# A change to a kernel

A Trainium2 kernel in Tile for eight cores. Each change is traced through the code before it is run; then its result is given, and at the end why.

## The inputs

From the reference program:

~~~python
D_MODEL = 2048
BATCH = 1
SEQ = 256
DEPTH = 1
CHUNK = 64
N_META = 16
LEFT_PAD = CHUNK - N_META
Q_BLOCK = 128
MLA_HEADS = 16
Q_LORA = 512
KV_LORA = 512
QK_NOPE = 128
QK_ROPE = 64
V_HEAD = 128
MLA_WIDTH = MLA_HEADS * V_HEAD
MLA_SCALE = (QK_NOPE + QK_ROPE) ** -0.5
RET_HEADS = 8
RET_DK = 256
RET_DV = 256
RET_WIDTH = RET_HEADS * RET_DV
ROPE_BASE = 10000.0
IN_SIZES = (Q_LORA, KV_LORA, QK_ROPE, RET_HEADS * RET_DK, RET_HEADS * RET_DK, RET_WIDTH, RET_WIDTH, D_MODEL, D_MODEL)
IN_WIDTH = sum(IN_SIZES)
N_GROUPS = 4
EXPERTS_PER_GROUP = 8
N_EXPERTS = N_GROUPS * EXPERTS_PER_GROUP
TOP_K = 2
D_FF_EXPERT = 512
MOE_BLOCK = 128
ALPHA = (2.0 * DEPTH) ** 0.25
BETA = (8.0 * DEPTH) ** -0.25
LN_EPS = 1e-5
kernel_name = 'hybrid_mla_retention_hmoe_deepnorm'
_drawn_inputs = setup_float32
def setup_float32(seed: int = 0) -> dict:
    key = jax.random.key(0)
    ks = jax.random.split(key, 24)
    f32 = jnp.float32
    def nrm(k, shape, scale):
        return jax.random.normal(k, shape, f32) * scale
    return {
        'x': nrm(ks[0], (BATCH, SEQ, D_MODEL), 1.0),
        'meta': nrm(ks[1], (N_META, D_MODEL), 1.0),
        'ln_in_g': 1.0 + nrm(ks[2], (D_MODEL,), 0.02),
        'ln_in_b': nrm(ks[3], (D_MODEL,), 0.02),
        'w_in': nrm(ks[4], (DEPTH, D_MODEL, IN_WIDTH), D_MODEL ** -0.5),
        'w_uq': nrm(ks[5], (DEPTH, Q_LORA, MLA_HEADS * (QK_NOPE + QK_ROPE)), Q_LORA ** -0.5),
        'w_ukv': nrm(ks[6], (DEPTH, KV_LORA, MLA_HEADS * (QK_NOPE + V_HEAD)), KV_LORA ** -0.5),
        'cq_g': 1.0 + nrm(ks[7], (DEPTH, Q_LORA), 0.02),
        'ckv_g': 1.0 + nrm(ks[8], (DEPTH, KV_LORA), 0.02),
        'ret_gn_g': 1.0 + nrm(ks[9], (DEPTH, RET_WIDTH), 0.02),
        'w_pa': nrm(ks[10], (DEPTH, MLA_WIDTH, D_MODEL), BETA * MLA_WIDTH ** -0.5),
        'w_pb': nrm(ks[11], (DEPTH, RET_WIDTH, D_MODEL), BETA * RET_WIDTH ** -0.5),
        'w_out': nrm(ks[12], (DEPTH, D_MODEL, D_MODEL), BETA * D_MODEL ** -0.5),
        'ln1_g': 1.0 + nrm(ks[13], (DEPTH, D_MODEL), 0.02),
        'ln1_b': nrm(ks[14], (DEPTH, D_MODEL), 0.02),
        'w_group': nrm(ks[15], (DEPTH, D_MODEL, N_GROUPS), D_MODEL ** -0.5),
        'b_group': nrm(ks[16], (DEPTH, N_GROUPS), 0.01),
        'w_expert': nrm(ks[17], (DEPTH, D_MODEL, N_EXPERTS), D_MODEL ** -0.5),
        'b_expert': nrm(ks[18], (DEPTH, N_EXPERTS), 0.01),
        'w1': nrm(ks[19], (DEPTH, N_EXPERTS, D_MODEL, D_FF_EXPERT), D_MODEL ** -0.5),
        'w3': nrm(ks[20], (DEPTH, N_EXPERTS, D_MODEL, D_FF_EXPERT), D_MODEL ** -0.5),
        'w2': nrm(ks[21], (DEPTH, N_EXPERTS, D_FF_EXPERT, D_MODEL), BETA * D_FF_EXPERT ** -0.5),
        'ln2_g': 1.0 + nrm(ks[22], (DEPTH, D_MODEL), 0.02),
        'ln2_b': nrm(ks[23], (DEPTH, D_MODEL), 0.02),
    }
def setup_float32(seed=0):
    import zlib
    import numpy as np
    out = dict(_drawn_inputs(seed))
    spreads = {}
    factors = {'w_uq': 2.671,
     'cq_g': 8.0,
     'ckv_g': 8.0,
     'ret_gn_g': 32.166,
     'b_expert': 16.603,
     'ln2_g': 22.495,
     'ln2_b': 22.981,
     'b_group': 40.806}
    for name, (base, spread) in spreads.items():
        noise = np.random.default_rng([zlib.crc32(name.encode()), seed]).standard_normal(out[name].shape)
        drawn = base * np.exp(spread * noise) if base else spread * noise
        out[name] = __import__('jax').numpy.asarray(drawn.astype(out[name].dtype))
    for name, factor in factors.items():
        out[name] = (out[name] * factor).astype(out[name].dtype)
    return out
def setup_inputs():
    return {k: jnp.asarray(v).astype(jnp.bfloat16) for k, v in setup_float32(0).items()}
~~~

## The kernel

This version passes the check below. Parts that the changes do not touch are left out, as marked.

~~~python
import numpy as np
import ml_dtypes
import concourse.bass as bass
import concourse.tile as tile
from concourse import mybir
from concourse.kernels.custom_comms.mesh import (
    tile_mesh_allgather_device,
    tile_mesh_alltoall_device,
)
F32 = mybir.dt.float32
BF16 = mybir.dt.bfloat16
H16 = mybir.dt.float16
U32 = mybir.dt.uint32
ALU = mybir.AluOpType
ACT = mybir.ActivationFunctionType
AX = mybir.AxisListType
NC = 8
GROUPS = [list(range(NC))]
D = 2048
KT = 16
NX = 256
NM = 16
NT = NX + NM
EPS = 1e-5
ALPHA = 2.0 ** 0.25
MLA_SCALE = 192.0 ** -0.5
CAP = 64
ARENA = 190 * 1024
DEPTH_Q = 4
PAYF = NT // 2 + 4
O_RQ = 1088
O_RK = O_RQ + 2048
O_RV = O_RK + 2048
O_RG = O_RV + 2048
O_GA = O_RG + 2048
O_GB = O_GA + 2048
def input_shard_spec():
    ax = ("core_a", "core_b", "hbm")
    return {
        "w_uq": (None, None, ax),
        "w_ukv": (None, None, ax),
        "w_pa": (None, None, ax),
        "w_pb": (None, None, ax),
        "w_out": (None, ax, None),
        "ret_gn_g": (None, ax),
        "w1": (None, ax, None, None),
        "w3": (None, ax, None, None),
        "w2": (None, ax, None, None),
    }
def _positions():
    pos = np.zeros(NT)
    pos[:NX] = NM + np.arange(NX)
    pos[NX:] = np.arange(NM)
    return pos
def _rope(dim):
    inv = 10000.0 ** (-np.arange(0, dim, 2, dtype=np.float64) / dim)
    ang = inv[:, None] * _positions()[None, :]
    return np.cos(ang), np.sin(ang)
def _consts():
# ... lines 60 to 66 left out
    e["ident"] = np.ascontiguousarray(np.eye(128).astype(np.float16)).view(np.float32)
    selk = np.zeros((24, 6, 128))
    for i in range(6):
        for p in range(128):
            selk[i * 4 + p % 4, i, p] = 1
    selk = selk.reshape(24, -1)
    cb, sb = _rope(256)
    f["cosb"], f["sinb"] = cb, sb
    ca, sa = _rope(64)
    f["cosa"] = np.concatenate([ca] * 4, 0)
# ... lines 77 to 83 left out
    for t in range(2):
        for j in range(2):
            mneg[j, t, :] = np.where(tok_chunk > 2 * t + j, -1e30, 0.0)
    bf["mneg"] = mneg.reshape(2, -1)
    pa = np.zeros((128, 128))
# ... lines 89 to 93 left out
    hf["perma"], hf["permb"] = pa, pb
    hf["upper"] = np.triu(np.ones((128, 128)), 1) - 4096.0 * np.eye(128)
    band = np.zeros((128, 135))
    for p in range(128):
        band[p, 7 + 8 * (p % 16)] = 1
    hf["band"] = band
    f["iota"] = np.broadcast_to(np.arange(CAP) - 4096.0, (128, CAP))
    f["io32"] = np.broadcast_to(np.arange(32), (128, 32))
    f["grp32"] = np.broadcast_to(np.arange(32) // 8, (128, 32))
    hm = np.zeros((128, 2))
    for p in range(128):
        hm[p, (p // 32) % 2] = 1
    f["hmask"] = hm
    dec = np.zeros((8, 128, 3, NX))
    n = np.arange(NX)
    for h in range(8):
        g = 1.0 - 2.0 ** (-5.0 - h)
        for t in range(2):
            m = t * 128 + np.arange(128)
            d = n[None, :] - m[:, None]
            dec[h, :, t, :] = np.where(d >= 0, g ** np.maximum(d, 0), 0.0) / 16.0
        m = np.arange(NM)
        dec[h, :NM, 2, :] = g ** (16 + n[None, :] - m[:, None]) / 16.0
    return bf, hf, f, e, selk, dec.reshape(8, 128, 3 * NX)
def _pack(parts, dt):
    offs, cols, o = {}, [], 0
    for k, v in parts.items():
        offs[k] = (o, v.shape[1])
        cols.append(v)
        o += v.shape[1]
    return offs, np.ascontiguousarray(np.concatenate(cols, 1).astype(dt))
PLACED = {
    "selk": (0, 6, 1536), "lnr": (0, 6, 1024), "cfl": (0, 9, 4872), "dec": (0, 3, 3072), "wr": (0, 8, 1280), "cb": (0, 5, 1344), "ch": (0, 17, 1038), "est": (0, 17, 768),
    "wre": (0, 0, 1024), "wrg": (0, 0, 128), "ones": (0, 9, 256),
    "lnv0": (0, 1, 1024), "lnv1": (0, 1, 1024), "lnv2": (6, 8, 1024), "lnv3": (6, 8, 1024), "lnv4": (6, 17, 1024), "lnv5": (6, 17, 1024),
    "xo": (0, 0, 1024), "xm": (0, 0, 1024), "l0h": (0, 0, 1024), "lmh": (0, 0, 1024), "l0hr": (0, 1, 1024), "lmhr": (0, 3, 512),
    "l0t1": (0, 1, 2048), "lmt1": (0, 0, 2048), "l1t1": (8, 9, 2048), "l2t1": (17, 17, 2048), "sqj": (0, 17, 1024),
    "hall": (0, 6, 8192), "payf": (1, 2, 560), "csq": (1, 1, 1088), "callf": (0, 4, 4480), "h0": (1, 8, 2048),
    "sd": (3, 3, 1536), "kvt": (4, 6, 3072), "qn": (4, 5, 1024), "qrh": (4, 5, 1024), "kn": (5, 5, 1088), "krw": (2, 2, 544), "kro": (2, 5, 544),
    "rot_rq": (2, 3, 1024), "rot_rk": (2, 3, 1088), "rvT": (2, 3, 1088), "rv": (2, 3, 1536), "gT": (3, 4, 2048), "wrp": (3, 4, 2048), "oT": (3, 6, 2048),
    "qr": (4, 5, 512), "prb0": (5, 6, 1088), "prb1": (5, 6, 1088), "gate_ga": (5, 6, 1024), "gate_gb": (6, 6, 1024), "m_pb": (6, 7, 2048), "m_pa": (6, 7, 2048),
    "pT0": (6, 6, 1536), "pT1": (6, 6, 1536), "mT": (6, 7, 1024), "oall1": (3, 6, 8192), "oall0": (4, 6, 8192),
    "part": (7, 8, 8192), "recv": (6, 8, 8192), "l1r": (8, 8, 2048), "h1b": (8, 9, 1024), "h1all": (7, 16, 8192), "hr": (8, 8, 1024), "h1": (8, 17, 2048),
    "P": (9, 9, 1024), "PW": (9, 9, 1024), "xT": (9, 14, 8192), "PWT": (9, 16, 1024), "Y": (12, 16, 8192), "part2": (15, 17, 8192), "recv2": (14, 17, 8192),
    "l2r": (17, 17, 2048), "yo": (17, 17, 1024), "yall0": (16, 17, 4096), "yall1": (16, 17, 4096),
    "w_c": (0, 2, 8192), "w_rq": (0, 2, 8192), "w_rk": (0, 2, 8192), "w_rv": (0, 2, 8192), "w_rg": (0, 3, 8192), "w_lat": (0, 4, 8192), "w_ga": (0, 5, 8192), "w_gb": (0, 6, 8192),
    "w_pb": (0, 6, 8192), "w_pa": (0, 6, 8192), "w_o": (0, 7, 8192),
}
LAST = 17
FIRST_EXPERT_STAGE = 3
class Plan:
    def __init__(self, size):
        self.size, self.placed = size, {}
    def find(self, n, p0, p1):
        busy = sorted((o, o + m) for o, m, q0, q1 in self.placed.values() if q0 <= p1 and p0 <= q1)
        at = 0
        for lo, hi in busy:
            if lo - at >= n:
                break
            at = max(at, hi)
        return at if at + n <= self.size else None
    def add(self, name, n, p0, p1):
        n = -(-n // 32) * 32
        at = self.find(n, p0, p1)
        assert at is not None, f"no room for {name}"
        self.placed[name] = (at, n, p0, p1)
    def add_early(self, name, n, p0, p1):
        for p in range(p0, p1 + 1):
            if self.find(n, p, p1) is not None:
                self.add(name, n, p, p1)
                return p
        raise AssertionError(f"no room for {name}")
def kernel(tc, ins, outs):
    nc = tc.nc
    out = outs[0]
    pid = nc.sync.partition_id()
    cbf, chf, cf, ce, cselk, cdec = _consts()
    obf, abf = _pack(cbf, ml_dtypes.bfloat16)
    ohf, ahf = _pack(chf, np.float16)
    of, af = _pack(cf, np.float32)
    oe, ae = _pack(ce, np.float32)
    d_e = nc.inline_tensor(ae, "cst_e")
    d_sk = nc.inline_tensor(np.ascontiguousarray(cselk.astype(ml_dtypes.bfloat16)), "cst_sk")
    d_oh = nc.inline_tensor(np.ascontiguousarray(np.eye(8).astype(ml_dtypes.bfloat16)), "cst_oh")
    d_bf = nc.inline_tensor(abf, "cst_bf")
    d_hf = nc.inline_tensor(ahf, "cst_hf")
    d_f = nc.inline_tensor(af, "cst_f")
    d_dec = nc.inline_tensor(np.ascontiguousarray(cdec.astype(np.float32)), "cst_dec")
    with (
        tc.sbuf_pool(name="const", bufs=1) as cp,
        tc.sbuf_pool(name="act", bufs=1) as ap,
        tc.sbuf_pool(name="tmp", bufs=2) as tp,
        tc.sbuf_pool(name="tq", bufs=6) as tq,
        tc.sbuf_pool(name="arena", bufs=1) as ar,
        tc.psum_pool(name="ps", bufs=8) as pp,
    ):
        _n = [0]
        def psum(dt=F32):
            _n[0] += 1
            return pp.tile([128, 2048 // (4 if dt == F32 else 2)], dt, name=f"ps{_n[0]}", tag="ps")
        plan = Plan(ARENA)
        for nm, (p0, p1, n) in sorted(PLACED.items(), key=lambda kv: -kv[1][2]):
            plan.add(nm, n, p0, p1)
        order = []
        for pr_ in range(2):
            for e in (2 * pr_, 2 * pr_ + 1):
                order += [(f"w{x}_{e}_{half}", 10 + e + pr_) for half in range(2) for x in (1, 3)]
            order += [(f"w2_{e}_{half}", 12 + 3 * pr_) for e in (2 * pr_, 2 * pr_ + 1) for half in range(2)]
        loads, stage = {}, FIRST_EXPERT_STAGE
        for nm, last in order:
            stage = plan.add_early(nm, 8192, stage, last)
            loads.setdefault(stage, []).append(nm)
        def A(shape, dt, name):
            if name not in plan.placed:
                return ap.tile(shape, dt, name=name)
            return ar.tile(shape, dt, name=name, offset=plan.placed[name][0])
        wexp = {}
        def start_stage(p):
            for nm in loads.get(p, ()):
                x, e, half = nm[1], int(nm[3]), int(nm[5])
                t = A([128, 4096], BF16, nm)
                if x == "2":
                    v = t[:].rearrange("p (f c) -> p f c", f=4)
                    wload(v, ins["w2"][0, e, :, half * 1024:(half + 1) * 1024].rearrange("(f p) c -> p f c", p=128))
                else:
                    v = t[:].rearrange("p (k c) -> p k c", k=KT)
                    wload(v, ins["w" + x][0, e, :, half * 256:(half + 1) * 256].rearrange("(k p) c -> p k c", p=128))
                wexp[nm] = v
        _e = [0]
        def evac(out_ap, in_ap):
            _e[0] += 1
            if _e[0] % 2:
                nc.vector.tensor_copy(out_ap, in_ap)
            else:
                nc.scalar.copy(out_ap, in_ap)
        issued = []
        gate = []
        def wdma(out_ap, in_ap):
            i = nc.sync.dma_start(out=out_ap, in_=in_ap)
            if len(issued) >= DEPTH_Q:
                tc.add_manual_dep(
                    i.ins, issued[-DEPTH_Q].ins.name,
                    mybir.DependencyInfo(mybir.DependencyClass.Sync, mybir.DependencyReason.DATA))
            while gate:
                tc.add_manual_dep(
                    i.ins, gate.pop().ins.name,
                    mybir.DependencyInfo(mybir.DependencyClass.Sync, mybir.DependencyReason.DATA))
            issued.append(i)
        def wload(t3, src):
            n = t3.shape[1]
            if n >= 4:
                for q in range(4):
                    sl = slice(q * n // 4, (q + 1) * n // 4)
                    wdma(t3[:, sl], src[:, sl])
            else:
                m = t3.shape[2] // 2
                for j in range(n):
                    for q in range(2):
                        sl = slice(q * m, (q + 1) * m)
                        wdma(t3[:, j, sl], src[:, j, sl])
        est = A([128, ae.shape[1]], F32, "est")
        blkm = est[:, oe["blk"][0]:oe["blk"][0] + 128]
        ident = est[:, oe["ident"][0]:oe["ident"][0] + 64].bitcast(H16)
        selk = A([24, 6, 128], BF16, "selk")
        lnr = A([24, 512], BF16, "lnr")
        lnames = ("ln_in_g", "ln_in_b", "ln1_g", "ln1_b", "ln2_g", "ln2_b")
        def lnload(eng, i):
            nm = lnames[i]
            v = ins[nm][:] if nm.startswith("ln_in") else ins[nm][0, :]
            eng.dma_start(out=lnr[i * 4:(i + 1) * 4], in_=v.rearrange("(c n) -> c n", c=4))
        lnload(nc.scalar, 0)
        lnload(nc.scalar, 1)
        nc.scalar.dma_start(out=selk[:].rearrange("p i m -> p (i m)"), in_=d_sk[:, :])
        xo = A([128, 512], BF16, "xo")
        nc.sync.dma_start(out=xo[:], in_=ins["x"][0, bass.ds(pid * 32, 32), :].rearrange("i (c n) -> (i c) n", c=4))
        nc.sync.dma_start(out=est[:], in_=d_e[:, :])
        w_in = ins["w_in"]
        def win_cols(off, n):
            return w_in[0, :, bass.ds(off, n)].rearrange("(k p) c -> p k c", p=128)
        wc = A([128, 4096], BF16, "w_c")
        wc3 = wc[:].rearrange("p (k c) -> p k c", k=KT)
        wdma(wc3[:, :, 0:128], win_cols(pid * 128, 128))
        xm = A([64, 512], BF16, "xm")
        nc.sync.dma_start(out=xm[:], in_=ins["meta"][:, :].rearrange("i (c n) -> (i c) n", c=4))
        wmain = {}
        def load_main(nm, src):
            t = A([128, 4096], BF16, "w_" + nm)
            t3 = t[:].rearrange("p (k c) -> p k c", k=KT)
            wload(t3, src)
            wmain[nm] = t3
        def CB(k):
            if k == "ident":
                return ident
            if k in ohf:
                o, n = ohf[k]
                return ch[:, o:o + n]
            o, n = obf[k]
            return cb[:, o:o + n]
        def CF(k):
            o, n = of[k]
            return cfl[:, o:o + n]
        nhalf = A([128, 1], F32, "nh")
        nc.vector.memset(nhalf[:], -0.5)
        onef = A([128, 1], F32, "onef")
        nc.vector.memset(onef[:], 1.0)
        oneb = A([1, 32], BF16, "oneb")
        nc.vector.memset(oneb[:], 1.0)
        ones = A([128, 128], H16, "ones")
        nc.vector.memset(ones[:], 1.0)
        def rsqrt(ap_, n=1):
            nc.gpsimd.tensor_tensor(ap_, ap_, nhalf[0:ap_.shape[0], 0:1].broadcast_to([ap_.shape[0], n]), op=ALU.pow)
        epsr = A([1, 4], F32, "epsr")
        nc.vector.memset(epsr[:], 0.0)
# ... lines 307 to 311 left out
        def spread(i):
            p = psum()
            rows = 8 if i < 2 else 24
            nc.tensor.matmul(p[:], selk[0:rows, i, :], lnr[0:rows], start=True, stop=True)
            tl = A([128, 512], BF16, f"lnv{i}")
            nc.scalar.copy(tl[:], p[:])
            lnv.append(tl)
# ... lines 319 to 330 left out
            return t1, rs
        spread(0)
        spread(1)
        sqj = A([128, 512], H16, "sqj")
        def ln_in(src, n, nm):
            s2 = A([128, 2], F32, nm + "s2")
            nc.vector.tensor_reduce(s2[0:n, 0:1], src, axis=AX.X, op=ALU.add)
            nc.scalar.activation(sqj[0:n], src, ACT.Square, accum_out=s2[0:n, 1:2])
            t1, rs = ln_tail(src, s2[0:n], n, nm, lnv[0][0:n], 0)
            h16 = A([128, 512], H16, nm + "h")
            nc.vector.scalar_tensor_tensor(h16[0:n], t1[0:n], rs[0:n, 0:1], lnv[1][0:n], op0=ALU.mult, op1=ALU.add)
            hr = A([128, 4 * n], H16, nm + "hr")
            hr4 = hr[:].rearrange("p (j c i) -> p j i c", j=4, c=4)
            for b in range(2):
                pt = psum(H16)
                for j in range(2):
                    nc.tensor.transpose(pt[:, j * n:(j + 1) * n], h16[0:n, (2 * b + j) * 128:(2 * b + j + 1) * 128], ident[0:n, 0:n])
                pt4 = pt[:, 0:2 * n].rearrange("p (j i c) -> p j i c", j=2, c=4)
                ev = (nc.scalar.copy if b else nc.vector.tensor_copy)(hr4[:, 2 * b:2 * b + 2], pt4)
            return t1, rs, hr, ev
        t1_0, rs_0, hr0, ev0 = ln_in(xo[:], 128, "l0")
        hallt = A([128, NC, 512], H16, "hall")
        tile_mesh_allgather_device(tc, hallt[:], hr0[:], "R p f -> S p R f", replica_groups=GROUPS)
        gate.append(ev0)
        load_main("rq", win_cols(pid * 256 + O_RQ, 256))
        wdma(wc3[:, :, 128:192], w_in[0, :, 1024:1088].rearrange("(k p) c -> p k c", p=128))
        load_main("rk", win_cols(pid * 256 + O_RK, 256))
        vec8 = A([8, 128], BF16, "vec8")
        nc.sync.dma_start(out=vec8[0:4], in_=ins["cq_g"][0, :].rearrange("(k p) -> k p", p=128))
        nc.sync.dma_start(out=vec8[4:8], in_=ins["ckv_g"][0, :].rearrange("(k p) -> k p", p=128))
        oh = A([8, 1], BF16, "oh")
        nc.sync.dma_start(out=oh[:], in_=d_oh[bass.ds(pid, 1), :].rearrange("o p -> p o"))
        cfl = A([128, af.shape[1]], F32, "cfl")
        nc.sync.dma_start(out=cfl[:], in_=d_f[:, :])
        ch = A([128, ahf.shape[1]], H16, "ch")
        nc.sync.dma_start(out=ch[:], in_=d_hf[:, :])
        cb = A([2, abf.shape[1]], BF16, "cb")
        nc.sync.dma_start(out=cb[:], in_=d_bf[:, :])
        dec = A([128, 3, NX], F32, "dec")
        nc.sync.dma_start(out=dec[:].rearrange("p t n -> p (t n)"), in_=d_dec[bass.ds(pid, 1), :, :].rearrange("o p n -> p (o n)"))
        gnr = A([2, 128], BF16, "gnr")
        nc.sync.dma_start(out=gnr[:], in_=ins["ret_gn_g"][0, :].rearrange("(j p) -> j p", j=2))
        load_main("rv", win_cols(pid * 256 + O_RV, 256))
        load_main("rg", win_cols(pid * 256 + O_RG, 256))
        wlat = A([128, 4096], BF16, "w_lat")
        wuq = wlat[:, 0:1536].rearrange("p (s c) -> p s c", s=4)
        wukv = wlat[:, 1536:3584].rearrange("p (s c) -> p s c", s=4)
        wdma(wuq, ins["w_uq"][0].rearrange("(s p) c -> p s c", p=128))
        wdma(wukv, ins["w_ukv"][0].rearrange("(s p) c -> p s c", p=128))
        load_main("ga", win_cols(pid * 256 + O_GA, 256))
        load_main("gb", win_cols(pid * 256 + O_GB, 256))
        for nm in ("pb", "pa"):
            load_main(nm, ins["w_" + nm][0].rearrange("(k p) c -> p k c", p=128))
        wo = A([128, 4096], BF16, "w_o")
        wo3 = wo[:].rearrange("p (j c) -> p j c", j=2)
        wload(wo3, ins["w_out"][0].rearrange("(j p) c -> p j c", p=128))
        wr = A([128, 4, 4, 40], BF16, "wr")
        nc.vector.memset(wr[:], 0.0)
        for i in range(2, 6):
            lnload(nc.sync, i)
        wrg = A([128, 4, 4, 4], BF16, "wrg")
        nc.sync.dma_start(out=wrg[:], in_=ins["w_group"][0].rearrange("(c p j) e -> p c j e", c=4, j=4))
        wre = A([128, 4, 4, 32], BF16, "wre")
        nc.sync.dma_start(out=wre[:], in_=ins["w_expert"][0].rearrange("(c p j) e -> p c j e", c=4, j=4))
        nc.gpsimd.tensor_copy(wr[:, :, :, 0:4], wrg[:])
        nc.gpsimd.tensor_copy(wr[:, :, :, 8:40], wre[:])
        rb = A([1, 40], BF16, "rb")
        nc.vector.memset(rb[:], -1e30)
        nc.sync.dma_start(out=rb[:, 0:4], in_=ins["b_group"][0:1, :])
        nc.sync.dma_start(out=rb[:, 8:40], in_=ins["b_expert"][0:1, :])
        _, _, hm, _ = ln_in(xm[:], 64, "lm")
        hv = hallt[:].rearrange("p r (j c i) -> p r j c i", j=4, c=4)
        hmv = hm[:].rearrange("p (j c i) -> p j c i", j=4, c=4)
        def hx(k):
            c, j = divmod(k, 4)
            return hv[:, :, j, c, :]
        def o3(p_ap):
            return p_ap.rearrange("p (r i) -> p r i", r=8)
        def projT(w3, c0, m, meta):
            px = psum()
            for k in range(KT):
                nc.tensor.matmul(o3(px[0:m, 0:NX]), w3[:, k, c0:c0 + m], hx(k), start=k == 0, stop=k == KT - 1)
            if not meta:
                return px, None
            pm = psum()
            for k in range(KT):
                nc.tensor.matmul(pm[0:m, 0:NM], w3[:, k, c0:c0 + m], hmv[:, k % 4, k // 4, :], start=k == 0, stop=k == KT - 1)
            return px, pm
        start_stage(1)
        pg_ = psum()
        nc.tensor.matmul(pg_[:, 0:1], vec8[:], oh[:], start=True, stop=True)
        gsl = A([128, 1], F32, "gsl")
        nc.vector.tensor_copy(gsl[:], pg_[:, 0:1])
        px, pm = projT(wc3, 0, 128, True)
        payf = A([128, PAYF], F32, "payf")
        pay = payf[:, 0:NT // 2].bitcast(H16)
        csq = A([128, NT], F32, "csq")
# ... lines 428 to 444 left out
        def rope_key():
            px, pm = projT(wc3, 128, 64, True)
            krw = A([64, NT], H16, "krw")
            nc.scalar.copy(krw[:, 0:NX], px[0:64, 0:NX])
            nc.scalar.copy(krw[:, NX:NT], pm[0:64, 0:NM])
            krA, krB = psum(), psum()
            nc.tensor.matmul(krA[:, 0:NT], CB("perma")[0:64], krw[:], start=True, stop=True)
            nc.tensor.matmul(krB[:, 0:NT], CB("permb")[0:64], krw[:], start=True, stop=True)
            kro = A([128, NT], H16, "kro")
            rope_mix(kro[:], krA[:, 0:NT], krB[:, 0:NT], CF("cosa"), CF("sina"), NT)
            return kro
        def rope_mix(dst, A, B, cos, sin, n):
            t1 = tq.tile([128, NT], F32, name="rt1", tag="t")
            t2 = tq.tile([128, NT], F32, name="rt2", tag="t")
            nc.vector.tensor_tensor(t1[:, :n], A, cos, op=ALU.mult)
            nc.vector.tensor_tensor(t2[:, :n], B, sin, op=ALU.mult)
            nc.vector.tensor_tensor(dst, t1[:, :n], t2[:, :n], op=ALU.add)
        rot = {}
        for nm, n in (("rq", NX), ("rk", NT)):
            r = A([128, 2, n], H16, "rot_" + nm)
            ph = [projT(wmain[nm], half * 128, 128, n == NT) for half in range(2)]
            for i, lo, w in ((0, 0, NX), (1, NX, NM)):
                if lo >= n:
                    continue
                a0, a1 = ph[0][i][:, 0:w], ph[1][i][:, 0:w]
                cs, sn = CF("cosb")[:, lo:lo + w], CF("sinb")[:, lo:lo + w]
                tt = [tq.tile([128, NT], F32, name=f"q{j}", tag="t") for j in range(4)]
                nc.vector.tensor_tensor(tt[0][:, :w], a0, cs, op=ALU.mult)
                nc.vector.tensor_tensor(tt[1][:, :w], a0, sn, op=ALU.mult)
                nc.vector.tensor_tensor(tt[2][:, :w], a1, sn, op=ALU.mult)
                nc.vector.tensor_tensor(tt[3][:, :w], a1, cs, op=ALU.mult)
                nc.vector.tensor_tensor(r[:, 0, lo:lo + w], tt[0][:, :w], tt[2][:, :w], op=ALU.subtract)
                nc.vector.tensor_tensor(r[:, 1, lo:lo + w], tt[3][:, :w], tt[1][:, :w], op=ALU.add)
            rot[nm] = r
        kro = rope_key()
        rvT = A([128, 2, NT], H16, "rvT")
        for half in range(2):
            px, pm = projT(wmain["rv"], half * 128, 128, True)
            nc.scalar.copy(rvT[:, half, 0:NX], px[:, 0:NX])
            nc.vector.tensor_copy(rvT[:, half, NX:NT], pm[:, 0:NM])
        start_stage(3)
        sd = A([128, 3, NX], H16, "sd")
        for t, n, q0 in ((0, 128, 0), (1, 128, 128), (2, NM, 0)):
            pS = psum()
            for half in range(2):
                nc.tensor.matmul(pS[:n, q0:NX], rot["rk"][:, half, t * 128:t * 128 + n], rot["rq"][:, half, q0:NX], start=half == 0, stop=half == 1)
            nc.vector.tensor_tensor(sd[:n, t, q0:NX], pS[:n, q0:NX], dec[:n, t, q0:NX], op=ALU.mult)
        rv = A([128, 3, 256], H16, "rv")
        for t, n in ((0, 128), (1, 128), (2, NM)):
            pv = psum(H16)
            for half in range(2):
                nc.tensor.transpose(pv[:n, half * 128:(half + 1) * 128], rvT[:, half, t * 128:t * 128 + n], ident)
            nc.scalar.copy(rv[:n, t, :], pv[:n, 0:256])
        pgn = psum()
        nc.tensor.matmul(pgn[:, 0:2], gnr[:], ident[0:2, 0:2], start=True, stop=True)
        gng = A([128, 2], F32, "gng")
        nc.vector.tensor_scalar(gng[:], pgn[:, 0:2], 0.5, None, op0=ALU.mult)
        gT = A([128, 2, NX], F32, "gT")
        for half in range(2):
            px, _ = projT(wmain["rg"], half * 128, 128, False)
            th = tq.tile([128, NX], F32, name="gth", tag="t")
            nc.scalar.activation(th[:], px[:, 0:NX], ACT.Tanh, scale=0.5)
            nc.vector.scalar_tensor_tensor(th[:], th[:], 1.0, px[:, 0:NX], op0=ALU.add, op1=ALU.mult)
# ... lines 508 to 510 left out
        for blk in range(4):
            x1 = w4[:, :, :, 128:160]
            x2 = w4[:, :, :, 160:192]
            src = (x1, x2, x2, x1)[blk]
            nc.gpsimd.tensor_copy(wrp[:, :, blk * 64:(blk + 1) * 64].rearrange("p s (h c) -> p s h c", h=2), src)
        oT = A([128, 2, 2, NX], H16, "oT")
        obs = []
        for t in range(2):
# ... lines 519 to 522 left out
            st = tp.tile([128, 6], F32, name="gst", tag="gst")
            mv = tp.tile([128, 2], F32, name="gmv", tag="gmv")
            nc.vector.bn_stats(st[:], po[:, 0:256])
            nc.vector.bn_aggr(mv[:], st[:])
            rs = tp.tile([128, 1], F32, name="grs", tag="grs")
            nc.vector.tensor_scalar(rs[:], mv[:, 1:2], EPS, None, op0=ALU.add)
            rsqrt(rs[:])
            ob = tp.tile([128, 256], H16, name="ob", tag="ob")
# ... lines 531 to 556 left out
        for ps_, o in ((pA, 0), (pB, 128)):
            for s in range(4):
                nc.tensor.matmul(ps_[:, 0:NX], wrp[:, s, o:o + 128], call[:, s, 0:NX], start=s == 0, stop=s == 3)
        qr = A([128, NX], H16, "qr")
        rope_mix(qr[:], pA[:, 0:NX], pB[:, 0:NX], CF("cosa")[:, 0:NX], CF("sina")[:, 0:NX], NX)
        qrh = A([128, 2, NX], H16, "qrh")
        for h in range(2):
            nc.vector.tensor_scalar(qrh[:, h, :], qr[:], CF("hmask")[:, h:h + 1], None, op0=ALU.mult)
        pbT = psum(H16)
        for t in range(2):
# ... lines 567 to 580 left out
        for h in range(2):
            for t in range(2):
# ... lines 583 to 587 left out
                mx = tp.tile([128, 1], F32, name="mx", tag="mx")
                nc.vector.tensor_reduce(mx[:], pS[:, 0:NT], axis=AX.X, op=ALU.max, negate=True)
                nb = tp.tile([128, 1], F32, name="nb", tag="nb")
                nc.vector.tensor_tensor(nb[:], mx[:], r5[:, t:t + 1], op=ALU.mult)
                pr = tq.tile([128, NT], F32, name="pr", tag="t")
                sm = tp.tile([128, 1], F32, name="sm", tag="sm")
                nc.scalar.activation(pr[:], pS[:, 0:NT], ACT.Exp, bias=nb[:, 0:1], scale=r5[:, t:t + 1], accum_out=sm[:])
                ri = tp.tile([128, 1], F32, name="ri", tag="ri")
                nc.vector.reciprocal(ri[:], sm[:])
                if t == 0:
                    prbt = A([128, 2, NT], H16, f"prb{h}")
                prb = prbt[:, t, :]
                nc.vector.tensor_scalar(prb, pr[:], ri[:, 0:1], None, op0=ALU.mult)
                prbs[h, t] = prb
        gt = {}
        def merge_gate(nm):
            g = A([128, 2, NX], H16, "gate_" + nm)
            for j in range(2):
                pg, _ = projT(wmain[nm], j * 128, 128, False)
                nc.scalar.activation(g[:, j, :], pg[:, 0:NX], ACT.Tanh, scale=0.5)
            gt[nm] = g
        def merge_proj(b, nm, gn):
            m = A([128, 2, NX], F32, "m_" + nm)
            o4 = oall[b][:].rearrange("p r (j n) -> p (r j) n", j=2)
            for j in range(2):
                pm = psum()
                for k in range(KT):
                    nc.tensor.matmul(pm[:, 0:NX], wmain[nm][:, k, j * 128:(j + 1) * 128], o4[:, k, :], start=k == 0, stop=k == KT - 1)
                nc.vector.scalar_tensor_tensor(m[:, j, :], gt[gn][:, j, :], 1.0, pm[:, 0:NX], op0=ALU.add, op1=ALU.mult)
            return m
        merge_gate("ga")
        start_stage(6)
        pT = {}
        for h in range(2):
            pT[h] = A([128, 3, NX], H16, f"pT{h}")
            pPT = psum(H16)
            for t in range(2):
                for kt, n, o in ((0, 128, t * 128), (1, 128, 256), (2, NM, 384 + t * 128)):
                    if kt == 1 and t == 0:
                        continue
                    nc.tensor.transpose(pPT[:n, o:o + 128], prbs[h, t][:, kt * 128:kt * 128 + n], ident)
            nc.vector.tensor_copy(pT[h][:, 0, :], pPT[:, 0:256])
            nc.scalar.copy(pT[h][:, 1, 128:NX], pPT[:, 256:384])
            nc.scalar.copy(pT[h][:NM, 2, :], pPT[:NM, 384:640])
        for h in range(2):
            po = psum()
            vs = slice(h * 256 + 128, h * 256 + 256)
            nc.tensor.matmul(po[:, 0:NX], kvt[:, 0, vs], pT[h][:, 0, :], start=True, stop=False)
            nc.tensor.matmul(po[:, 0:NX], kvt[:NM, 2, vs], pT[h][:NM, 2, :], start=False, stop=False)
            nc.tensor.matmul(po[:, 128:NX], kvt[:, 1, vs], pT[h][:, 1, 128:NX], start=False, stop=True)
            evac(oT[:, 0, h, :], po[:, 0:NX])
        tile_mesh_allgather_device(tc, oall[0][:], oT[:, 0].rearrange("p j n -> p (j n)"), "R p f -> S p R f", replica_groups=GROUPS)
        merge_gate("gb")
        mb = merge_proj(1, "pb", "gb")
        for i in range(2, 6):
            spread(i)
        ma = merge_proj(0, "pa", "ga")
        mT = A([128, 2, NX], H16, "mT")
        for j in range(2):
            nc.vector.tensor_tensor(mT[:, j, :], ma[:, j, :], mb[:, j, :], op=ALU.add)
        start_stage(7)
        part = A([128, 4096], H16, "part")
        recv = A([128, 4096], H16, "recv")
        for t in range(2):
            for c in range(4):
                p = psum()
                for j in range(2):
                    nc.tensor.matmul(p[:], mT[:, j, t::2], wo3[:, j, c * 512:(c + 1) * 512], start=j == 0, stop=j == 1)
                evac(part[:, (t * 4 + c) * 512:(t * 4 + c + 1) * 512], p[:])
            tile_mesh_alltoall_device(tc, recv[:, t * D:(t + 1) * D], part[:, t * D:(t + 1) * D], "R (S a) f -> S (R a) f", replica_groups=GROUPS)
        start_stage(8)
        def fold(src, order):
            p = psum()
            for i, u in enumerate(order):
                nc.tensor.matmul(p[:], CB("band")[:, 7 - u:135 - u], src[:, i * 512:(i + 1) * 512], start=i == 0, stop=i == 7)
            return p
        def ln_res(pf, sc, res, nm, g, b, dst):
            r = A([128, 512], F32, nm + "r")
            s2 = A([128, 2], F32, nm + "s2")
            nc.vector.scalar_tensor_tensor(r[:], pf[:], sc, res, op0=ALU.mult, op1=ALU.add, accum_out=s2[:, 0:1])
            nc.scalar.activation(sqj[:], r[:], ACT.Square, accum_out=s2[:, 1:2])
            t1, rs = ln_tail(r[:], s2[:], 128, nm, g, 2)
            if dst is not None:
                nc.vector.scalar_tensor_tensor(dst, t1[:], rs[:, 0:1], b, op0=ALU.mult, op1=ALU.add)
            return t1, rs
# ... lines 673 to 686 left out
        T = 32
        pl, plb = psum(), psum()
        n = 0
        for j in range(4):
            for c in range(4):
                lhs = hr[:, j, c * 32:(c + 1) * 32]
                nc.tensor.matmul(plb[0:T, 0:40], lhs, wr[:, c, j, :], start=n == 0, stop=False)
                nc.tensor.matmul(pl[0:T, 0:40], lhs, wr[:, c, j, :], start=n == 0, stop=n == 15)
                n += 1
        nc.tensor.matmul(plb[0:T, 0:40], oneb[:], rb[:], start=False, stop=True)
        g8 = A([T, 8], F32, "g8")
        gi = A([T, 8], U32, "gi")
        nc.vector.max(g8[:], plb[0:T, 0:8])
        nc.vector.max_index(gi[:], g8[:], plb[0:T, 0:8])
        gf = A([T, 1], F32, "gf")
        nc.vector.tensor_copy(gf[:], gi[:, 0:1])
        eb = A([T, 32], F32, "eb")
        nc.vector.tensor_scalar(eb[:], CF("grp32")[:T], gf[:, 0:1], -1e30, op0=ALU.not_equal, op1=ALU.mult)
        nc.vector.tensor_tensor(eb[:], eb[:], plb[0:T, 8:40], op=ALU.add)
        e8 = A([T, 8], F32, "e8")
        ei = A([T, 8], U32, "ei")
        nc.vector.max(e8[:], eb[:])
        nc.vector.max_index(ei[:], e8[:], eb[:])
        ef = A([T, 2], F32, "ef")
# ... lines 711 to 720 left out
        gm = A([T, 1], F32, "gm")
        nc.vector.tensor_reduce(gm[:], pl[0:T, 0:4], axis=AX.X, op=ALU.max, negate=True)
        ge = A([T, 4], F32, "ge")
        gsum = A([T, 1], F32, "gsum")
# ... lines 725 to 734 left out
        G = A([T, 32], F32, "G")
# ... lines 736 to 743 left out
        nc.tensor.matmul(pP[:, 0:8], CB("upper"), Mkb[:], start=True, stop=False)
        nc.tensor.matmul(pP[:, 4:8], ones[:], Mkb[:, 0:4], start=False, stop=True)
        P = A([128, 8, CAP], H16, "P")
        PW = A([128, 8, CAP], H16, "PW")
# ... lines 748 to 760 left out
        PWT = A([128, 2, 2, 128], H16, "PWT")
# ... lines 762 to 767 left out
        Y = A([128, 2, D], H16, "Y")
        part2 = A([128, 2, 2, 2, 512], H16, "part2")
        recv2 = A([128, 4096], H16, "recv2")
        def up(e, hh):
            for half in range(2):
                pa_, pb_ = psum(), psum()
                for x, p in ((1, pa_), (3, pb_)):
                    tv = wexp[f"w{x}_{e}_{half}"]
                    for f in range(2):
                        for k in range(KT):
                            nc.tensor.matmul(p[:, f * CAP:(f + 1) * CAP], tv[:, k, f * 128:(f + 1) * 128], xT[:, k, e * CAP:(e + 1) * CAP], start=k == 0, stop=k == KT - 1)
                th = tq.tile([128, 2 * CAP], F32, name="eth", tag="t")
                nc.scalar.activation(th[:], pa_[:, 0:2 * CAP], ACT.Tanh, scale=0.5)
                nc.vector.scalar_tensor_tensor(th[:], th[:], 1.0, pa_[:, 0:2 * CAP], op0=ALU.add, op1=ALU.mult)
                nc.vector.tensor_tensor(hh[:, half * 2:half * 2 + 2, :].rearrange("p f s -> p (f s)"), th[:], pb_[:, 0:2 * CAP], op=ALU.mult)
        def down(pr_, hs, c):
            py = psum()
            for f in range(4):
                for ee in range(2):
                    w = wexp[f"w2_{pr_ * 2 + ee}_{c // 2}"]
                    nc.tensor.matmul(py[ee * 64:(ee + 1) * 64, :], hs[ee][:, f, :], w[:, f, (c % 2) * 512:(c % 2 + 1) * 512], start=f == 0, stop=f == 3)
            evac(Y[:, pr_, c * 512:(c + 1) * 512], py[:])
        def combine(c):
            for t in range(2):
                p = psum()
                for pr_ in range(2):
                    nc.tensor.matmul(p[:], PWT[:, pr_, t, :], Y[:, pr_, c * 512:(c + 1) * 512], start=pr_ == 0, stop=pr_ == 1)
                evac(part2[:, c // 2, t, c % 2, :], p[:])
        def send(half):
            tile_mesh_alltoall_device(
                tc, recv2[:, half * 2048:(half + 1) * 2048], part2[:, half].rearrange("p t c n -> p (t c n)"),
                "R (S a) f -> S (R a) f", replica_groups=GROUPS)
        for pr_ in range(2):
            hs = []
            for ee in range(2):
                e = pr_ * 2 + ee
                start_stage(10 + e + pr_)
                hh = tp.tile([128, 4, CAP], H16, name="hh", tag=f"hh{ee}")
# ... lines 806 to 826 left out
        for h in range(2):
# ... lines 828 to 830 left out
            tile_mesh_allgather_device(tc, yall[:], yo[:, cs], "R (a u) n -> S (R a) (u n)", sizes={"u": 8, "a": 16}, replica_groups=GROUPS)
            (nc.scalar if h else nc.sync).dma_start(out=o2[:, :, h, :], in_=yall[:].rearrange("p (u n) -> p u n", u=8))
~~~

## The check

Each version is built for the chip and then run in the instruction-level simulator with its race detector on. The run must end, and the outputs must be finite and agree with the reference within bounds. A version can fail by a data race, a semaphore race, a deadlock, NaN or inf, wrong values, a read of memory that it has not written, or a refusal by the build. The simulator fills memory that was never written with NaN and refuses most reads of bytes that still belong to an earlier tile. Tile gives a tile its slot at its first write; tiles of one tag take their slots in the order in which the code first writes them, while other ready work may be reordered; a deadlock over slots is found when the kernel is built.

## Change 1, to the kernel above

~~~diff
--- before.py
+++ after.py
@@ -25,7 +25,7 @@
 ALPHA = 2.0 ** 0.25
 MLA_SCALE = 192.0 ** -0.5
 CAP = 64
-ARENA = 190 * 1024
+ARENA = 36 * 1024 + 512 + 20 * 8192
 DEPTH_Q = 4
 PAYF = NT // 2 + 4
 O_RQ = 1088
@@ -123,30 +123,30 @@
         o += v.shape[1]
     return offs, np.ascontiguousarray(np.concatenate(cols, 1).astype(dt))
 PLACED = {
-    "selk": (0, 6, 1536), "lnr": (0, 6, 1024), "cfl": (0, 9, 4872), "dec": (0, 3, 3072), "wr": (0, 8, 1280), "cb": (0, 5, 1344), "ch": (0, 17, 1038), "est": (0, 17, 768),
-    "wre": (0, 0, 1024), "wrg": (0, 0, 128), "ones": (0, 9, 256),
-    "lnv0": (0, 1, 1024), "lnv1": (0, 1, 1024), "lnv2": (6, 8, 1024), "lnv3": (6, 8, 1024), "lnv4": (6, 17, 1024), "lnv5": (6, 17, 1024),
+    "selk": (0, 6.3, 1536), "lnr": (0, 6.3, 1024), "cfl": (0, 9, 4872), "dec": (0, 3, 3072), "wr": (6, 8, 1280), "cb": (0, 5, 1344), "ch": (0, 17, 1038), "est": (0, 17, 768),
+    "wre": (6, 6, 1024), "wrg": (6, 6, 128), "ones": (0, 9, 256),
+    "lnv0": (0, 1, 1024), "lnv1": (0, 1, 1024), "lnv2": (6.3, 8, 1024), "lnv3": (6.3, 8, 1024), "lnv4": (6.3, 17, 1024), "lnv5": (6.3, 17, 1024),
     "xo": (0, 0, 1024), "xm": (0, 0, 1024), "l0h": (0, 0, 1024), "lmh": (0, 0, 1024), "l0hr": (0, 1, 1024), "lmhr": (0, 3, 512),
     "l0t1": (0, 1, 2048), "lmt1": (0, 0, 2048), "l1t1": (8, 9, 2048), "l2t1": (17, 17, 2048), "sqj": (0, 17, 1024),
     "hall": (0, 6, 8192), "payf": (1, 2, 560), "csq": (1, 1, 1088), "callf": (0, 4, 4480), "h0": (1, 8, 2048),
     "sd": (3, 3, 1536), "kvt": (4, 6, 3072), "qn": (4, 5, 1024), "qrh": (4, 5, 1024), "kn": (5, 5, 1088), "krw": (2, 2, 544), "kro": (2, 5, 544),
     "rot_rq": (2, 3, 1024), "rot_rk": (2, 3, 1088), "rvT": (2, 3, 1088), "rv": (2, 3, 1536), "gT": (3, 4, 2048), "wrp": (3, 4, 2048), "oT": (3, 6, 2048),
-    "qr": (4, 5, 512), "prb0": (5, 6, 1088), "prb1": (5, 6, 1088), "gate_ga": (5, 6, 1024), "gate_gb": (6, 6, 1024), "m_pb": (6, 7, 2048), "m_pa": (6, 7, 2048),
-    "pT0": (6, 6, 1536), "pT1": (6, 6, 1536), "mT": (6, 7, 1024), "oall1": (3, 6, 8192), "oall0": (4, 6, 8192),
+    "qr": (4, 5, 512), "prb0": (5, 6, 1088), "prb1": (5, 6, 1088), "gate_ga": (5, 6.6, 1024), "gate_gb": (6, 6.3, 1024), "m_pb": (6.3, 7, 2048), "m_pa": (6.6, 7, 2048),
+    "pT0": (6, 6, 1536), "pT1": (6, 6, 1536), "mT": (6.6, 7, 1024), "oall1": (3, 6.3, 8192), "oall0": (4, 6.6, 8192),
     "part": (7, 8, 8192), "recv": (6, 8, 8192), "l1r": (8, 8, 2048), "h1b": (8, 9, 1024), "h1all": (7, 16, 8192), "hr": (8, 8, 1024), "h1": (8, 17, 2048),
     "P": (9, 9, 1024), "PW": (9, 9, 1024), "xT": (9, 14, 8192), "PWT": (9, 16, 1024), "Y": (12, 16, 8192), "part2": (15, 17, 8192), "recv2": (14, 17, 8192),
     "l2r": (17, 17, 2048), "yo": (17, 17, 1024), "yall0": (16, 17, 4096), "yall1": (16, 17, 4096),
-    "w_c": (0, 2, 8192), "w_rq": (0, 2, 8192), "w_rk": (0, 2, 8192), "w_rv": (0, 2, 8192), "w_rg": (0, 3, 8192), "w_lat": (0, 4, 8192), "w_ga": (0, 5, 8192), "w_gb": (0, 6, 8192),
-    "w_pb": (0, 6, 8192), "w_pa": (0, 6, 8192), "w_o": (0, 7, 8192),
+    "w_c": (0, 2.1, 8192), "w_rq": (0, 2, 8192), "w_rk": (0, 2.1, 8192), "w_rv": (0, 2.2, 8192), "w_rg": (0, 3, 8192), "w_lat": (0, 4, 8192), "w_ga": (0, 5, 8192), "w_gb": (0, 6, 8192),
+    "w_pb": (0, 6.3, 8192), "w_pa": (0, 6.6, 8192), "w_o": (0, 7, 8192),
 }
-LAST = 17
-FIRST_EXPERT_STAGE = 3
+FIRST_EXPERT_STAGE = 2.2
+STAGES = [0, 1, 2, 2.1, 2.2, 3, 4, 5, 6, 6.3, 6.6, 7, 8, 9, 10, 11, 12, 13, 14, 15, 16, 17]
 class Plan:
     def __init__(self, size):
-        self.size, self.placed = size, {}
+        self.size, self.placed, self.base = size, {}, 0
     def find(self, n, p0, p1):
-        busy = sorted((o, o + m) for o, m, q0, q1 in self.placed.values() if q0 <= p1 and p0 <= q1)
-        at = 0
+        busy = sorted((o, o + m) for o, m, q0, q1 in self.placed.values() if q0 <= p1 and p0 <= q1 and o + m > self.base)
+        at = self.base
         for lo, hi in busy:
             if lo - at >= n:
                 break
@@ -157,8 +157,10 @@
         at = self.find(n, p0, p1)
         assert at is not None, f"no room for {name}"
         self.placed[name] = (at, n, p0, p1)
+    def close_small(self):
+        self.base = max(o + m for o, m, _, _ in self.placed.values())
     def add_early(self, name, n, p0, p1):
-        for p in range(p0, p1 + 1):
+        for p in [q for q in STAGES if p0 <= q <= p1]:
             if self.find(n, p, p1) is not None:
                 self.add(name, n, p, p1)
                 return p
@@ -192,7 +194,9 @@
             _n[0] += 1
             return pp.tile([128, 2048 // (4 if dt == F32 else 2)], dt, name=f"ps{_n[0]}", tag="ps")
         plan = Plan(ARENA)
-        for nm, (p0, p1, n) in sorted(PLACED.items(), key=lambda kv: -kv[1][2]):
+        for nm, (p0, p1, n) in sorted(PLACED.items(), key=lambda kv: (kv[1][2] >= 8192, kv[1][0] - kv[1][1], -kv[1][2])):
+            if n >= 8192 and not plan.base:
+                plan.close_small()
             plan.add(nm, n, p0, p1)
         order = []
         for pr_ in range(2):
@@ -275,6 +279,11 @@
         wdma(wc3[:, :, 0:128], win_cols(pid * 128, 128))
         xm = A([64, 512], BF16, "xm")
         nc.sync.dma_start(out=xm[:], in_=ins["meta"][:, :].rearrange("i (c n) -> (i c) n", c=4))
+        vec8 = A([8, 128], BF16, "vec8")
+        nc.sync.dma_start(out=vec8[0:4], in_=ins["cq_g"][0, :].rearrange("(k p) -> k p", p=128))
+        nc.sync.dma_start(out=vec8[4:8], in_=ins["ckv_g"][0, :].rearrange("(k p) -> k p", p=128))
+        oh = A([8, 1], BF16, "oh")
+        nc.sync.dma_start(out=oh[:], in_=d_oh[bass.ds(pid, 1), :].rearrange("o p -> p o"))
         wmain = {}
         def load_main(nm, src):
             t = A([128, 4096], BF16, "w_" + nm)
@@ -355,11 +364,6 @@
         load_main("rq", win_cols(pid * 256 + O_RQ, 256))
         wdma(wc3[:, :, 128:192], w_in[0, :, 1024:1088].rearrange("(k p) c -> p k c", p=128))
         load_main("rk", win_cols(pid * 256 + O_RK, 256))
-        vec8 = A([8, 128], BF16, "vec8")
-        nc.sync.dma_start(out=vec8[0:4], in_=ins["cq_g"][0, :].rearrange("(k p) -> k p", p=128))
-        nc.sync.dma_start(out=vec8[4:8], in_=ins["ckv_g"][0, :].rearrange("(k p) -> k p", p=128))
-        oh = A([8, 1], BF16, "oh")
-        nc.sync.dma_start(out=oh[:], in_=d_oh[bass.ds(pid, 1), :].rearrange("o p -> p o"))
         cfl = A([128, af.shape[1]], F32, "cfl")
         nc.sync.dma_start(out=cfl[:], in_=d_f[:, :])
         ch = A([128, ahf.shape[1]], H16, "ch")
@@ -388,16 +392,6 @@
         nc.vector.memset(wr[:], 0.0)
         for i in range(2, 6):
             lnload(nc.sync, i)
-        wrg = A([128, 4, 4, 4], BF16, "wrg")
-        nc.sync.dma_start(out=wrg[:], in_=ins["w_group"][0].rearrange("(c p j) e -> p c j e", c=4, j=4))
-        wre = A([128, 4, 4, 32], BF16, "wre")
-        nc.sync.dma_start(out=wre[:], in_=ins["w_expert"][0].rearrange("(c p j) e -> p c j e", c=4, j=4))
-        nc.gpsimd.tensor_copy(wr[:, :, :, 0:4], wrg[:])
-        nc.gpsimd.tensor_copy(wr[:, :, :, 8:40], wre[:])
-        rb = A([1, 40], BF16, "rb")
-        nc.vector.memset(rb[:], -1e30)
-        nc.sync.dma_start(out=rb[:, 0:4], in_=ins["b_group"][0:1, :])
-        nc.sync.dma_start(out=rb[:, 8:40], in_=ins["b_expert"][0:1, :])
         _, _, hm, _ = ln_in(xm[:], 64, "lm")
         hv = hallt[:].rearrange("p r (j c i) -> p r j c i", j=4, c=4)
         hmv = hm[:].rearrange("p (j c i) -> p j c i", j=4, c=4)
@@ -477,6 +471,7 @@
                 nc.vector.tensor_tensor(r[:, 1, lo:lo + w], tt[3][:, :w], tt[1][:, :w], op=ALU.add)
             rot[nm] = r
         kro = rope_key()
+        start_stage(2.2)
         rvT = A([128, 2, NT], H16, "rvT")
         for half in range(2):
             px, pm = projT(wmain["rv"], half * 128, 128, True)
@@ -617,6 +612,16 @@
             return m
         merge_gate("ga")
         start_stage(6)
+        wrg = A([128, 4, 4, 4], BF16, "wrg")
+        nc.sync.dma_start(out=wrg[:], in_=ins["w_group"][0].rearrange("(c p j) e -> p c j e", c=4, j=4))
+        wre = A([128, 4, 4, 32], BF16, "wre")
+        nc.sync.dma_start(out=wre[:], in_=ins["w_expert"][0].rearrange("(c p j) e -> p c j e", c=4, j=4))
+        nc.gpsimd.tensor_copy(wr[:, :, :, 0:4], wrg[:])
+        nc.gpsimd.tensor_copy(wr[:, :, :, 8:40], wre[:])
+        rb = A([1, 40], BF16, "rb")
+        nc.vector.memset(rb[:], -1e30)
+        nc.sync.dma_start(out=rb[:, 0:4], in_=ins["b_group"][0:1, :])
+        nc.sync.dma_start(out=rb[:, 8:40], in_=ins["b_expert"][0:1, :])
         pT = {}
         for h in range(2):
             pT[h] = A([128, 3, NX], H16, f"pT{h}")
@@ -638,9 +643,11 @@
             evac(oT[:, 0, h, :], po[:, 0:NX])
         tile_mesh_allgather_device(tc, oall[0][:], oT[:, 0].rearrange("p j n -> p (j n)"), "R p f -> S p R f", replica_groups=GROUPS)
         merge_gate("gb")
+        start_stage(6.3)
         mb = merge_proj(1, "pb", "gb")
         for i in range(2, 6):
             spread(i)
+        start_stage(6.6)
         ma = merge_proj(0, "pa", "ga")
         mT = A([128, 2, NX], H16, "mT")
         for j in range(2):
~~~

### Trace

1. The diff, hunk by hunk.
 - `ARENA` goes from 194560 to 201216 bytes.
 - `PLACED`: `wr` goes from (0, 8) to (6, 8), and `wre`, `wrg` from (0, 0) to (6, 6). `selk`, `lnr` end at 6.3 and `lnv2` to `lnv5` begin there. The gates, `m_pb`, `m_pa`, `mT`, `oall0`, `oall1` and some weights get fractional stages.
 - `STAGES`, `base`, `close_small` and a new sort key: tiles under 8192 bytes first, longest life first, then larger first.
 - `vec8`, `oh` and their loads move before `load_main`.
 - The `wrg`, `wre`, `rb` block moves after `start_stage(6)`.
 - `start_stage(2.2)`, `(6.3)` and `(6.6)` are added. No PSUM tag changes.

2. Does the moved block take all writers of `wr` with it? The context lines of its hunk keep `nc.vector.memset(wr[:], 0.0)` near the `w_out` load, before `ln_in(xm[:], 64, "lm")`. Also kept there is `wr = A([128, 4, 4, 40], BF16, "wr")`. So the first write of `wr` is still in stage 0 code, while the plan now says its bytes are free for others until stage 6. Whether that matters depends on which tiles the plan puts there.

3. Small-tile placement by hand, in sort order, sizes rounded to 32.
 - Life 17: `ch` 0–1056, `sqj` –2080, `est` –2848.
 - Life 10.7: `lnv4` 2848–3872, `lnv5` –4896.
 - Life 9: `cfl` (4872 rounds to 4896) 4896–9792, `h1` 9792–11840 (meets `cfl` at 8 and 9), `ones` –12096.
 - Life 7: `h0` 12096–14144; `PWT` from 12096 too, since (9, 16) misses (1, 8).
 - Life 6.3: `selk` fits below `h1`'s range at 9792–11328, as h1 starts at 8. `lnr` needs 1024, the gap 11328–11840 has 512, so it goes to 14144–15168.
 - Life 5: `cb` 2848–4192, under `lnv4`, `lnv5`.
 - Life 4: `callf` (0, 4), 4480 bytes. Gaps of 704 and 512 are too small, so it takes 15168–19648.

4. Next, life 3: `dec` 19648–22720, `oT` 22720–24768, `kro` 4192–4736, `lmhr` 11328–11840. Life 2: `kvt` (4, 6), 3072 bytes, goes first. It meets `callf` at stage 4 and takes the range of `dec`, 19648–22720. Then `wr` (6, 8), 1280 bytes. Busy for it are 0–4896 (with `lnv4`, `lnv5`), `cfl`, `h1` at 8, `ones`, `h0`, and `lnr` to 15168. `callf` ended at 4, so `q0 <= p1 and p0 <= q1` is false for it (p0 = 6, q1 = 4). `find` returns 15168, and `wr` gets 15168–16448, inside `callf`.

5. Who writes `callf`, and when? Its creating lines are left out, but its name, its 4480 bytes (8 × 560, eight cores' `payf`) and the printed reader `call[:, s, 0:NX]` show the gathered latent payload. The payload `payf` is allocated after `px, pm = projT(wc3, 0, 128, True)`, which comes after the memset of `wr`. So the gather into `callf` follows the memset in the code and depends on projections of `hallt`.

6. Which tile holds 15168–16448 first? At stage 0 no other tile is planned across those bytes: `lnr` ends at 15168 and stage 0 tiles of life 1 or 0 must avoid `callf` as well, because its planned life starts at 0. The memset has no input, so it is ready at once and `wr` takes the bytes at this first write.

7. When does `wr` give them back? Its last readers are `nc.tensor.matmul(pl[0:T, 0:40], lhs, wr[:, c, j, :], ...)` and the `plb` one, with `lhs` from `hr`, a stage 8 tile. The path to `hr` runs through `ln_res` on the folded `recv`, the exchange of `part`, `mT`, `ma`, `oall[0]`, `pT`, the softmax, `qr`, and the matmuls `wrp[:, s, o:o + 128], call[:, s, 0:NX]`. Those need `callf`. So `callf` cannot be first written until `wr` is released, and `wr` cannot be released until `callf` has been read. That is a cycle.

8. Could reordering escape it? The scheduler may delay ready work, yet the memset needs only the Vector engine and precedes the gather by a full exchange and the 16-step `projT`. Even a memset held back would need `callf` to be written first, against code order and with no edge asking for it. In the earlier plan `wr` had (0, 8) and shared with nothing live in 0–8, so the early memset was harmless there.

9. Does the build refuse earlier, in the plan? Continuing the placement, the life-1 tiles of stages 2 and 3 stack up: `gT` 24768–26816, `wrp` –28864, `rv` –30400, `rot_rk` –31488, `rvT` –32576, `rot_rq` –33600, then `sd` –35136. That is the highest small tile found, below 36 × 1024 + 512 = 37376, so 20 slots of 8192 remain above `base`. At stage 0 eleven weight tiles and `hall` use 12. No small or stage 0 assertion is seen to fire. The whole SBUF sum cannot be formed, as several `ap` tiles are in omitted lines: about 208 KiB is usable by the Trainium skill's SBUF page, which leaves about 11,600 bytes outside the arena. The `tq` pool takes 6 × 1088 = 6528 of it. This stays a small open risk.

10. The remaining places. `lnv2` to `lnv5` are first written by `spread(2)` to `spread(5)`, after `start_stage(6.3)` and after the last `gb` use. `selk` and `lnr` still live at 6.3, so their reads hold. `wre`, `wrg` are created, loaded and copied within stage 6 code, matching (6, 6). `rb` is not in `PLACED` and lands in `ap`; its memset and two loads keep their order, and the read in `plb` is later. `vec8` and `oh` are only loaded sooner, before the `pg_` matmul. `w_c` and `w_rk` end at 2.1, and `start_stage(2.2)` follows `rope_key()`, their last use. `w_rv` is still read after that call, and its life reaches 2.2 inclusive, so no expert load overlaps it. `w_pb`, `oall1` end at 6.3 and `start_stage(6.6)` follows `merge_proj(1, ...)`; that closes too.

11. Weighing: the one certain fault is `wr`, first written in stage 0 but planned from 6, over `callf`, which is needed before `wr` can be released. It is a cycle over arena bytes, to be met when the kernel is built. Behind it, much less likely, are an SBUF overflow at build and, if the arena did not hold `callf` back, a read of another tile's bytes. The forecast is a deadlock.

Verdict before the run: it deadlocks (chance of passing: 4 in 100).

### Result

The version deadlocked.

~~~text
concourse.bass_interp.DeadlockException: Deadlock detected!
Tile callf_329 (needed by I-331, InstRemoteDMABroadcastHostgenTriggerAnt from custom_comms/mesh.py::135) is waiting for a slot of tag 'offset=15168 bytes=4480 bufs=1 align_bytes=32' of pool 'arena' (bufs=1); live tiles on the bytes of that tag's free slots: wr_247.
Tile wrp_720 (needed by I-721, InstTensorCopy from kernel.py::510) is waiting for a slot of tag 'offset=26816 bytes=2048 bufs=1 align_bytes=32' of pool 'arena' (bufs=1); live tiles on the bytes of that tag's free slots: payf_316.
Tile w2_1_1_823 (needed by I-824, InstDMACopy from kernel.py::236) is waiting for a slot of tag 'offset=84288 bytes=8192 bufs=1 align_bytes=32' of pool 'arena' (bufs=1); all of that tag's slots are held by w_lat_219.
Tile wrg_934 (needed by I-935, InstDMACopy from kernel.py::616) is waiting for a slot of tag 'offset=4384 bytes=128 bufs=1 align_bytes=32' of pool 'arena' (bufs=1); live tiles on the bytes of that tag's free slots: kro_513.
If the tiles on a line above must be live at the same time, raise bufs= for their tag or give some of them another tag.
If tiles on the same bytes must be live at the same time, give one of them other bytes, for example with offset= or a larger ring window.
Core 0, ins I-334, InstRemoteDMABroadcastHostgenTriggerAnt from custom_comms/mesh.py::144 deadlocked waiting for instruction I-331, InstRemoteDMABroadcastHostgenTriggerAnt from custom_comms/mesh.py::135 to complete in instruction I-334
Core 0, ins I-335, InstRemoteWaitInc from custom_comms/mesh.py::156 deadlocked waiting for instruction I-334, InstRemoteDMABroadcastHostgenTriggerAnt from custom_comms/mesh.py::144 to complete in instruction I-335
Core 0, ins I-335, InstRemoteWaitInc from custom_comms/mesh.py::156 deadlocked waiting for instruction I-331, InstRemoteDMABroadcastHostgenTriggerAnt from custom_comms/mesh.py::135 to start in instruction I-335
[cut]
~~~

## Trying a fix

Steps 2 to 7 found it: callf_329, 4480 bytes at offset 15168, waits for wr_247, filled by the early memset. The lines for payf_316, w_lat_219 and kro_513 follow behind it. The first write of `wr` must move into stage 6, where its plan begins.

~~~diff
--- before.py
+++ after.py
@@ -389,6 +389,4 @@
         wo3 = wo[:].rearrange("p (j c) -> p j c", j=2)
         wload(wo3, ins["w_out"][0].rearrange("(j p) c -> p j c", p=128))
-        wr = A([128, 4, 4, 40], BF16, "wr")
-        nc.vector.memset(wr[:], 0.0)
         for i in range(2, 6):
             lnload(nc.sync, i)
@@ -613,4 +611,6 @@
         merge_gate("ga")
         start_stage(6)
+        wr = A([128, 4, 4, 40], BF16, "wr")
+        nc.vector.memset(wr[:], 0.0)
         wrg = A([128, 4, 4, 4], BF16, "wrg")
         nc.sync.dma_start(out=wrg[:], in_=ins["w_group"][0].rearrange("(c p j) e -> p c j e", c=4, j=4))
~~~

With the memset after `start_stage(6)`, `callf` is written first and `wr` waits only for its stage 4 readers. The memset still precedes both copies into `wr`. No size or offset changes, so the space total stays. The stage boundaries checked in step 10 match the last uses. What remains is a second misplaced life in left-out lines, hidden by this first cycle, or a queue held by the later router loads; a pass is likely. Chance of passing: 86 in 100.

The patched version passed the check.

The run confirms that with `wr` first written in stage 6 the build and simulator pass; the patched version was not run on a chip. It cures the fault and keeps the whole change, giving up only the early memset. The forecast's "waits only for its stage 4 readers" is false: recounted, `kn` (5, 5) gets 15168–16256, so `wr` waits for that tile too. That `payf_316`, `w_lat_219` and `kro_513` "follow behind it" rests partly on left-out lines.

## Why change 1 failed

A tile takes its bytes at its first write, whatever stages the plan gives it, and `find` lets tiles share bytes whenever their planned stages do not meet. An input-free memset can therefore hold bytes long before its planned start. In the original kernel the same early memset was protected by `"wr": (0, 8, 1280)`, which met every tile of stages 0 to 8.

On a chip. The build stops while the instructions are being ordered, so no program exists and nothing reaches a chip.

The trace in hindsight. Steps 2 to 7 decided it. Step 5 inferred the writer of `callf` from its name and size, since its creating lines are left out; the message bears it out.

Step 10 is false in "`start_stage(2.2)` follows `rope_key()`, their last use": that is the last use of `w_c` only. `w_rk` is last read by `projT(wmain[nm], ...)` in the `rot` loop, which is earlier, so the conclusion stands.

Step 9's top of 35136 agrees with the message, since 84288 − 6 × 8192 = 35136. Its SBUF doubt is settled by the patched version, which keeps the same arena size and passed. The second fault it held possible, an overflow, is not there.

To carry over. When a change moves the start of a tile's planned stages later in a hand-placed arena, check that the tile's very first write, a memset included, moves to that stage too. If it does not, look up which tiles of the stages in between now share its bytes and whether its release depends on one of them; where none shares them, the early write is harmless.
